# A change to a kernel

A Trainium2 kernel in Tile. Each change is traced through the code before it is run; then its result is given, and at the end why.

## The inputs

From the reference program:

~~~python
D_MODEL = 2048
BATCH = 1
SEQ = 256
DEPTH = 2
N_MIXERS = 2
N_CONV_LAYERS = (DEPTH + 1) // 2
N_DN_LAYERS = DEPTH // 2
CONV_KERNEL = 31
DN_HEAD_K = 128
DN_HEAD_V = 128
DN_NUM_K_HEADS = D_MODEL // DN_HEAD_K
DN_NUM_V_HEADS = 2 * DN_NUM_K_HEADS
DN_KEY_DIM = DN_NUM_K_HEADS * DN_HEAD_K
DN_VALUE_DIM = DN_NUM_V_HEADS * DN_HEAD_V
DN_QKV_DIM = 2 * DN_KEY_DIM + DN_VALUE_DIM
DN_IN_DIM = DN_QKV_DIM + DN_VALUE_DIM + 4 * DN_NUM_V_HEADS
DN_SHORT_CONV = 5
CHUNK = 64
FFN_HIDDEN = ((8 * D_MODEL // 3 + 255) // 256) * 256
RMS_EPS = 1e-6
LN_EPS = 1e-5
kernel_name = "hybrid_conformer_gdn_encoder"
~~~

The reference program's inputs, by name, type and shape:

~~~text
x: float32 [1, 256, 2048]
mix_norm: float32 [2, 2048]
ffn_norm: float32 [2, 2048]
final_norm: float32 [2048]
cv_w_pw1: float32 [1, 2048, 4096]
cv_b_pw1: float32 [1, 4096]
cv_w_dw: float32 [1, 31, 2048]
cv_b_dw: float32 [1, 2048]
cv_ln_g: float32 [1, 2048]
cv_ln_b: float32 [1, 2048]
cv_w_pw2: float32 [1, 2048, 2048]
cv_b_pw2: float32 [1, 2048]
dn_w_in: float32 [1, 2048, 12416]
dn_w_conv: float32 [1, 5, 8192]
dn_a_log: float32 [1, 2, 32]
dn_dt_bias: float32 [1, 2, 32]
dn_norm_w: float32 [1, 128]
dn_w_out: float32 [1, 4096, 2048]
ffn_w_gate_up: float32 [2, 2048, 11264]
ffn_w_down: float32 [2, 5632, 2048]
~~~

## The kernel

This version passes the check below. Parts that the changes do not touch are left out, as marked.

~~~python
from contextlib import ExitStack
import concourse.bass as bass
import concourse.tile as tile
from concourse import mybir
from concourse._compat import with_exitstack
F32 = mybir.dt.float32
F32R = mybir.dt.float32r
AF = mybir.ActivationFunctionType
ALU = mybir.AluOpType
AX = mybir.AxisListType
P = 128
S = 256
D = 2048
KD = D // P
FFN = 5632
KF = FFN // P
NKH = 16
NVH = 32
TAPS = 31
CK = 8
CS = 4
NEG = -1.0e30
PSB = {"lin": 3, "sum": 1, "a": 1, "b": 2, "g": 1}
HP = 550
OUT0 = 17
LAST = 2500
GATES = [4, 4, 2, 2, 2, 4, 3, 3, 4, 4]
FIRST = 4
SHIFTED = 6
NPE = [5] * 12 + [6, 6, 6, 9]
NPOOL = [11] * 12 + [11, 11, 11, 5]
NDIAG = 16
WP = 800
RAW = 3
HI = 4
XB = 6
PAR = {}
# ... lines 38 to 45 left out
NPAR = _n
CST = {}
NRES = PAR["wdw"]
_n = 0
for _name, _w in (
    ("ident", P), ("ones", P), ("le", P), ("ge", P), ("lt", P), ("gt", P), ("maskf", P), ("maskb", P),
    ("sel", 16), ("bmask", 4), ("fm", 1), ("bm", 1), ("sgn", 1), ("mhalf", 1),
    ("eps6", 1), ("eps5", 1),
):
    CST[_name] = _n
    _n += _w
NCST = _n
def fv(ap, off, *dims):
    return bass.AP(ap.tensor, ap.offset + off, [list(ap.ap[0]), *[list(d) for d in dims]])
class Trunk:
    def __init__(self, ctx, tc, x, par, cst, pw1, pw2, win, wout, gu, dn, out):
# ... lines 62 to 65 left out
        pool = lambda name, **kw: ctx.enter_context(tc.tile_pool(name=name, bufs=1, **kw))
# ... lines 67 to 70 left out
        self.ps = pool("psum", space=bass.MemoryType.PSUM)
        self.uid = 0
        self.pending = None
        self.ahead = self.more = None
        self.turn = False
        self.cst = self.cp.tile([P, NCST], F32, name="cst_sb")
        self.par = self.cp.tile([P, NRES], F32, name="par_sb")
        self.dram = pool("scratch", space=bass.MemoryType.DRAM)
        self.h_d = self.dram.tile([P, KD, S], F32, name="h_d")
    def new_h(self):
        self.hs = ExitStack()
        hp = self.hs.enter_context(self.tc.tile_pool(name=self.nm("resid"), bufs=1))
        self.h = [hp.tile([P, S], F32, tag=f"h{k}", name=self.nm(f"h{k}")) for k in range(KD)]
    def load_h(self, src, a=0, b=KD):
        for k in range(a, b):
            self.nc.sync.dma_start(self.h[k], src[:, k, :])
    def load_first(self, srcs):
        nc = self.nc
        raws = [self.raw_tile() for _ in range(2 * len(srcs))]
        part = lambda c, a, b: [
            nc.sync.dma_start(raws[c // CK * len(srcs) + i][:, (a + c % CK) * P : (b + c % CK) * P],
                              s[:, (c + a) * P : (c + b) * P]) for i, s in enumerate(srcs)]
        self.load_h(self.x, 0, 1)
        nc.scalar.dma_start(self.par, self.par_d[:, :NRES])
# ... lines 95 to 102 left out
    def free_h(self):
        self.hs.close()
    def nm(self, base):
        self.uid += 1
        return f"{base}_{self.uid}"
    def c(self, name, i=0, n=None):
        w = n if n is not None else 1
        return self.cst[:, CST[name] + i : CST[name] + i + w]
    def mat(self, name):
        return self.cst[:, CST[name] : CST[name] + P]
    def p(self, name, i=0):
        return self.par[:, PAR[name] + i : PAR[name] + i + 1]
    def raw_tile(self):
        self.turn = not self.turn
        pool = self.more if self.more is not None and self.turn else self.wp
        return pool.tile([P, CK * P], F32, tag="raw", bufs=RAW, name=self.nm("raw"))
    def raw_weights(self, src, k0, n):
        raw = self.raw_tile()
        self.nc.sync.dma_start(raw[:, : n * P], src[:, k0 * P : (k0 + n) * P])
        return raw
    def halves(self, raw, i, n, pool=None):
        nc = self.nc
        r = raw[:, i * P : (i + n) * P]
        hi, lo = ((pool or self.wp).tile([P, CS * P], F32R, tag=t, bufs=XB if pool else HI, name=self.nm(t))[:, : n * P]
                  for t in ("hi", "lo"))
        with self.tc.high_priority(WP):
            nc.scalar.copy(hi, r)
            nc.vector.tensor_tensor(lo, r, hi.bitcast(F32), op=ALU.subtract)
        return [(hi[:, x * P : (x + 1) * P], lo[:, x * P : (x + 1) * P]) for x in range(n)]
    def products(self, srcs, kt, acts, wide=False, tags=("lin",), pool=None, order=None):
        nc = self.nc
        order = order or range(kt)
        accs = [self.ps.tile([P, 512], F32, tag=t, bufs=PSB[t], name=self.nm("acc")) for t in tags]
        for k0 in range(0, kt, CK):
            n = min(CK, kt - k0)
            raws = self.ahead.pop(0) if self.ahead else [self.raw_weights(s, k0, n) for s in srcs]
            for i in range(0, n, CS):
                m = min(CS, n - i)
                ws = [self.halves(r, i, m, pool) for r in raws]
                for x in range(k0 + i, k0 + i + m):
                    k = order[x]
                    a = acts[k]
                    first, last = x == 0, x == kt - 1
                    for acc, w in zip(accs, ws):
                        hi, lo = w[k - k0 - i]
                        if wide:
                            if not first:
                                nc.tensor.matmul(acc[:, S:], lo, a[:, :S], start=False, stop=False)
                            nc.tensor.matmul(acc, hi, a, start=first, stop=last)
                            if first:
                                nc.tensor.matmul(acc[:, S:], lo, a[:, :S], start=False, stop=False)
                        else:
                            nc.tensor.matmul(acc[:, :S], hi, a[:, :S], start=first, stop=False)
                            nc.tensor.matmul(acc[:, :S], hi, a[:, S:], start=False, stop=False)
                            nc.tensor.matmul(acc[:, :S], lo, a[:, :S], start=False, stop=last)
        if self.pending is not None:
            with self.tc.high_priority(HP):
                self.rstd = self.pending()
            self.pending = None
        return [(acc[:, :S], acc[:, S:]) if wide else acc[:, :S] for acc in accs]
    def linear(self, src, kt, acts, wide=False):
        return self.products([src], kt, acts, wide)[0]
    def split(self, dst, src, eng=None):
        nc = self.nc
        nc.scalar.copy(dst[:, :S], src)
        (eng or nc.vector).tensor_tensor(dst[:, S:], src, dst[:, :S].bitcast(F32), op=ALU.subtract)
    def norm_begin(self):
        self.ss = self.sp.tile([P, S], F32, tag="ss", bufs=2, name=self.nm("ss"))
        self.ss_n = 0
        self.xs = [None] * KD
    def norm_tile(self, k, wname, wi, prep=True, first=None):
        nc = self.nc
        h = self.h[k]
        w = self.p(wname, wi + k)
        if prep:
            xs = self.xp.tile([P, 2 * S], F32R, tag=f"xs{k}", name=self.nm(f"xs{k}"))
            nc.scalar.activation(xs[:, :S], h, AF.Copy, scale=w)
            nc.vector.scalar_tensor_tensor(
                xs[:, S:], h, w, xs[:, :S].bitcast(F32), op0=ALU.mult, op1=ALU.subtract)
            self.xs[k] = xs
        sq = self.ss
        if self.ss_n:
            sq = (first or self.sp).tile([P, S], F32, tag="m" if first else "sq", bufs=4 if first else 1, name=self.nm("sq"))
        last = not prep and k == KD - 1
        if first:
            nc.scalar.activation(sq, h, AF.Square)
        else:
            (nc.vector if last else nc.gpsimd).tensor_tensor(sq, h, h, op=ALU.mult)
        self.rest = sq if last else None
        if last:
            self.warm(AF.Sqrt, self.ss)
        elif self.ss_n:
            (nc.vector if first else nc.gpsimd).tensor_tensor(self.ss, self.ss, sq, op=ALU.add)
        self.ss_n += 1
    def token_sum(self, *ts):
        acc = self.ps.tile([P, S], F32, tag="sum", bufs=PSB["sum"], name=self.nm("tsum"))
        for n, t in enumerate(ts):
            self.nc.tensor.matmul(acc, self.mat("ones"), t, start=(n == 0), stop=(n == len(ts) - 1))
        return acc
    def warm(self, func, after):
        t = self.sp.tile([P, 1], F32, tag="warm", bufs=1, name=self.nm("warm"))
        self.nc.scalar.activation(t, after[:, :1], func)
    def rsqrt(self, src, scale, eps, then=None, out=None):
        nc = self.nc
        r = self.sp.tile([P, S], F32, tag="rstd", bufs=2, name=self.nm("rstd"))
        nc.scalar.activation(r, src, AF.Sqrt, scale=scale, bias=eps)
        if then is not None:
            self.warm(then, r)
        out = r if out is None else out
        nc.vector.reciprocal(out, r)
        return out
    def norm_end(self):
        ss = [self.ss] if self.rest is None else [self.ss, self.rest]
        self.pending = lambda: self.rsqrt(self.token_sum(*ss), 1.0 / D, self.c("eps6"))
    def conv_module(self, next_norm):
# ... lines 218 to 220 left out
        with tc.tile_pool(name="conv", bufs=1, reuse_waits="tile") as cv:
# ... lines 222 to 227 left out
            new = lambda tag, bufs: cv.tile([P, S], F32, tag=tag, bufs=bufs, name=self.nm(tag))
            half = TAPS // 2
            wdw = cv.tile([P, KD * TAPS], F32, name="wdw")
            nc.sync.dma_start(wdw, self.par_d[:, NRES:])
            ups = []
            for i in range(4):
                up = cv.tile([P, S + 2 * half], F32, name=f"up{i}")
# ... lines 235 to 240 left out
            def add(key, t, n, last):
                if n == 0:
                    tag = "a" if key == "s1" else "sum"
                    sums[key] = self.ps.tile([P, S], F32, tag=tag, bufs=PSB[tag], name=self.nm(key))
                nc.tensor.matmul(sums[key], self.mat("ones"), t, start=(n == 0), stop=last)
            def second(j):
                d = us[j]
                if j < SHIFTED:
                    nc.gpsimd.tensor_tensor(d, d, shift, op=ALU.subtract)
                if j >= FIRST:
                    add("s1", d, j - FIRST, j == KD - 1)
                sq = new("lsq", 2)
                self.sq_done = nc.scalar.activation(sq, d, AF.Square)
                add("s2", sq, j, j == KD - 1)
                ds.append(d)
            for j in range(KD):
# ... lines 257 to 267 left out
                with tc.high_priority(LAST if j == KD - 1 else 0):
# ... lines 269 to 276 left out
                    if j == KD - 1:
                        own = self.ps.tile([P, S], F32, tag="b", bufs=PSB["b"], name=self.nm("own"))
                    diags = []
                    for t in range(2, 2 + npe):
                        g = cv.tile([P, P], F32, tag="diag", bufs=NDIAG, name=self.nm("diag"))
                        nc.scalar.activation(g, self.mat("ident"), AF.Copy, scale=w(t))
                        diags.append(g)
                    r = [self.ps.tile([P, S], F32, tag=g, bufs=PSB[g], name=self.nm("r")) for g in ("b", "g")]
# ... lines 285 to 323 left out
            known = nc.vector.scalar_tensor_tensor(var, sums["s2"], 1.0 / D, dq, op0=ALU.mult, op1=ALU.subtract)
            lr, ml = (self.ps.tile([P, S], F32, tag="b", bufs=PSB["b"], name=self.nm("ln")) for _ in range(2))
            self.rsqrt(var, 1.0, self.c("eps5"), AF.Silu, lr)
            order = range(KD)
            ys = [cv.tile([P, 2 * S], F32R, tag=f"y{j}", name=self.nm("y")) for j in order]
# ... lines 329 to 352 left out
    def ffn(self, layer, next_norm, prep=True, store=False):
        nc, tc, sp = self.nc, self.tc, self.sp
        xs = self.xs
        with tc.tile_pool(name=f"ffn{layer}", bufs=1, reuse_waits="tile") as fp:
            hid = []
            for j in range(KF):
                self.more = fp if j > 1 else None
                new = lambda tag: fp.tile([P, S], F32, tag=tag, bufs=2, name=self.nm(tag))
# ... lines 361 to 372 left out
                hs = fp.tile([P, 2 * S], F32R, tag=f"hs{j}", name=self.nm("hs"))
                self.split(hs, hf)
                hid.append(hs)
            self.norm_begin()
            for j in range(KD):
                for acc in self.linear(self.dn[layer, j], KF, hid, wide=True):
                    nc.vector.tensor_tensor(self.h[j], acc, self.h[j], op=ALU.add)
                if store:
                    nc.sync.dma_start(self.h_d[:, j, :], self.h[j])
                self.norm_tile(j, *next_norm, prep=prep)
            self.more = None
            self.norm_end()
    def deltanet(self, next_norm):
# ... lines 386 to 388 left out
        self.c_d = dram.tile([NVH, 2 * S], F32, name="c_d")
        self.rn_d = [dram.tile([4, S], F32, name=f"rn_d{g}") for g in range(NKH // 2)]
        self.a_d = [dram.tile([P, 1024], F32, name=f"a_d{v}") for v in range(NVH)]
        self.z_d = [dram.tile([P, S], F32, name=f"z_d{v}") for v in range(NVH)]
        self.y_d = [dram.tile([P, S], F32, name=f"y_d{v}") for v in range(NVH)]
        G = NKH // 2
        with (tc.tile_pool(name="dn0", bufs=1, reuse_waits="tile") as d0,
              tc.tile_pool(name="dn1", bufs=1, reuse_waits="tile") as d1):
            self.d0, self.d1 = d0, d1
            self.dn_setup()
            self.dn_gates()
            pb, rt, xd = {}, {}, {}
            gate = 0
            for p in range(G + 2):
                if p < G:
                    qk, rt[p] = self.dn_qk(p)
                if p >= 2:
                    v = [self.dn_v(4 * (p - 2) + i) for i in range(4)]
                    with tc.high_priority(HP):
                        on = self.dn_heads(p - 2, v, rt.pop(p - 2), pb.pop(p - 2))
                if p < G:
                    with tc.high_priority(HP):
                        xd[p] = self.dn_front(p, qk)
                        if p % 2:
                            inv = self.dn_lanes((xd[p - 1], xd[p]))
                            for x in range(2):
                                pb[p - 1 + x] = self.dn_inverse(x, xd.pop(p - 1 + x), *inv)
                for _ in range(GATES[p]):
                    self.dn_gate(gate)
                    gate += 1
                if p >= 2:
                    for i in range(4):
                        self.dn_out(4 * (p - 2) + i, on[i])
        self.new_h()
        self.load_h(self.h_d)
        with (tc.tile_pool(name="out0", bufs=1, reuse_waits="tile") as o0,
              tc.tile_pool(name="out1", bufs=1, reuse_waits="tile") as o1):
            ys = []
            for v in range(NVH):
                y = o0.tile([P, S], F32, tag="y", bufs=4, name=self.nm("y"))
                nc.sync.dma_start(y, self.y_d[v])
                t = (o0 if v < OUT0 else o1).tile([P, 2 * S], F32R, tag=f"ys{v}", name=self.nm("ys"))
                self.split(t, y)
                ys.append(t)
            self.norm_begin()
            first = self.products(self.wout[:2], NVH, ys, wide=True, tags=("lin", "lin"))
            for j in range(KD):
                for acc in first[j] if j < 2 else self.linear(self.wout[j], NVH, ys, wide=True):
                    nc.vector.tensor_tensor(self.h[j], acc, self.h[j], op=ALU.add)
                self.norm_tile(j, *next_norm)
            self.norm_end()
    DN = {
        "t": (S, 2), "u": (S, 2), "th": (S, 2), "s2": (S, 3), "qk": (S, 4), "hq": (S, 1), "rb": (2 * S, 1), "kk": (4 * P, 1), "kq": (4 * P, 1),
        "cb": (2 * S, 2), "e": (768, 2), "am": (1024, 2), "ar": (1024, 2), "zr": (S, 1), "xd": (16 * P, 2),
        "w0": (1024, 1), "w1": (1024, 1), "pd": (1024, 2), "F": (256, 2), "pb": (16 * P, 2), "z32": (8 * P, 1), "z64": (8 * P, 1), "bl": (8 * 64, 1),
        "w1s": (S, 2), "w2s": (S, 2), "rx": (S, 2), "ot": (S, 4), "on": (S, 4), "v": (S, 5),
        "stk": (1024, 1), "tri": (1024, 1), "na": (1, 1), "nwh": (1, 1), "dg": (128, 1), "cr": (64, 1),
        "os": (8, 2), "rn": (P, 1), "rt": (8, 3), "rs": (S, 1),
    }
    EARLY = {"stk", "tri", "z32", "z64", "bl", "xd", "w0", "w1", "pd", "F", "cb", "e", "am", "kk", "kq", "rb", "qk", "rn", "rs"}
    def d(self, tag, rows=P):
        n, bufs = self.DN[tag]
        pool = self.d0 if tag in self.EARLY else self.d1
        return pool.tile([rows, n], F32, tag=tag, bufs=bufs, name=self.nm(tag))
    def pst(self, tag, rows=P):
        n, bufs = S if tag in ("b", "sum") else 4 * P, PSB[tag]
        return self.ps.tile([rows, n], F32, tag=tag, bufs=bufs, name=self.nm("ps" + tag))
    def dn_setup(self):
        nc = self.nc
        self.S, self.T = self.d("stk"), self.d("tri")
        self.z32, self.z64, self.bl, self.pb = self.d("z32"), self.d("z64"), self.d("bl"), [self.d("pb"), self.d("pb")]
        for t in (self.z32, self.z64, self.bl, *self.pb):
            nc.gpsimd.memset(t, 0.0)
        nc.gpsimd.memset(self.S, 0.0)
        nc.gpsimd.memset(self.T, 0.0)
        nc.gpsimd.memset(fv(self.T, 0, (33, 32)), 1.0)
        self.na, self.nwh = self.d("na"), self.d("nwh")
        nc.scalar.activation(self.na, self.p("alog"), AF.Exp)
        nc.vector.tensor_scalar(self.na, self.na, -1.0, None, op0=ALU.mult)
        nc.vector.tensor_scalar(self.nwh, self.p("nw"), 0.5, None, op0=ALU.mult)
    def dn_gates(self):
        nc = self.nc
        V = nc.vector
        acc = self.linear(self.win[96], KD, self.xs)
        y, e, r, s, m, q = self.d("t"), self.d("u"), self.d("th"), self.d("s2"), self.d("th"), self.d("s2")
        V.tensor_tensor(y, acc, self.rstd, op=ALU.mult)
        V.tensor_scalar(y, y, self.c("sgn"), self.p("dtb"), op0=ALU.mult, op1=ALU.add)
        V.scalar_tensor_tensor(e, y, -1.0, y, op0=ALU.mult, op1=ALU.max)
        nc.scalar.activation(e, e, AF.Exp, scale=-1.0)
        V.tensor_scalar(m, y, 0.0, None, op0=ALU.max)
        V.tensor_scalar(r, e, 2.0, None, op0=ALU.add)
        V.reciprocal(r, r)
        V.tensor_tensor(s, e, r, op=ALU.mult)
        V.tensor_tensor(q, s, s, op=ALU.mult)
        V.tensor_scalar(r, q, 1.0 / 15, None, op0=ALU.mult)
        for d in (13, 11, 9, 7, 5, 3):
            V.scalar_tensor_tensor(r, r, 1.0 / d, q, op0=ALU.add, op1=ALU.mult)
        V.scalar_tensor_tensor(r, r, 1.0, s, op0=ALU.add, op1=ALU.mult)
        V.scalar_tensor_tensor(m, r, 2.0, m, op0=ALU.mult, op1=ALU.add)
        V.tensor_scalar(m, m, self.na, None, op0=ALU.mult)
        tp = self.pst("b")
        for b in range(2):
            nc.tensor.transpose(tp[:, b * P : (b + 1) * P], m[:, b * P : (b + 1) * P], self.mat("ident"))
        gt = self.d("v")
        nc.scalar.copy(gt, tp)
        gt = gt.rearrange("p (b r) -> p b r", b=2)
        mats = (self.mat("le"), self.mat("ge"))
        ct = self.pst("b")
        for d in range(2):
            c0 = 64 + 32 * d
            for b in range(2):
                nc.tensor.matmul(ct[:, 64 * d + 32 * b : 64 * d + 32 * b + 32], mats[d], gt[:, b, c0 : c0 + 32],
                                 start=True, stop=True)
            nc.tensor.matmul(ct[:, 128 + 32 * d : 160 + 32 * d], self.mat("lt" if d else "gt"),
                             gt[:, d, c0 : c0 + 32], start=True, stop=True)
        self.dg = self.d("dg").rearrange("p (d b v) -> p d b v", d=2, b=2)
        self.cr = self.d("cr").rearrange("p (d v) -> p d v", d=2)
        for d in range(2):
            V.scalar_tensor_tensor(self.dg[:, d], ct[:, 64 * d : 64 * d + 64].rearrange("p (b v) -> p b v", b=2),
                                   -1.0, gt[:, :, 32 * d : 32 * d + 32], op0=ALU.mult, op1=ALU.add)
            V.tensor_tensor(self.cr[:, d], ct[:, 128 + 32 * d : 160 + 32 * d], gt[:, d, 32 * d : 32 * d + 32],
                            op=ALU.add)
        cf = self.pst("a", 32)
        for d in range(2):
            for b in range(2):
                nc.tensor.matmul(cf[:, (2 * d + b) * P : (2 * d + b + 1) * P], gt[:, b, 64 + 32 * d : 96 + 32 * d],
                                 mats[d], start=True, stop=True)
        cs = self.d("cb", 32)
        nc.scalar.copy(cs, cf)
        nc.sync.dma_start(self.c_d, cs)
    def short_conv(self, n):
        nc = self.nc
        acc = self.linear(self.win[n], KD, self.xs)
        t, u = self.d("t"), self.d("u")
        w = lambda i: self.p("wcv", n * 5 + i)
        nc.vector.tensor_tensor(t, acc, self.rstd, op=ALU.mult)
        nc.scalar.activation(u, t, AF.Copy, scale=w(2))
        for i in (0, 1, 3, 4):
            s = i - 2
            lo, hi = max(0, -s), S - max(0, s)
            nc.vector.scalar_tensor_tensor(
                u[:, lo:hi], t[:, lo + s : hi + s], w(i), u[:, lo:hi], op0=ALU.mult, op1=ALU.add)
        return self.silu2(u, "s2" if n >= 2 * NKH else "qk")
    def silu2(self, u, tag):
        nc = self.nc
        th, s2 = self.d("th"), self.d(tag)
        nc.scalar.activation(th, u, AF.Tanh, scale=0.5)
        nc.vector.scalar_tensor_tensor(s2, th, 1.0, u, op0=ALU.add, op1=ALU.mult)
        return s2
    def dn_qk(self, g):
        nc = self.nc
        act = []
        ss = self.pst("sum")
        for r in range(4):
            s2 = self.short_conv((r % 2) * NKH + 2 * g + r // 2)
            sq = self.d("th")
            nc.scalar.activation(sq, s2, AF.Square)
            nc.tensor.matmul(ss[:4], self.c("sel", 4 * r, 4), sq, start=(r == 0), stop=(r == 3))
            act.append(s2)
        rs = self.d("rs", 4)
        nc.scalar.copy(rs, ss[:4])
        tp = self.pst("sum")
        for b in range(2):
            nc.tensor.transpose(tp[:, 4 * b : 4 * b + 4], rs[:, b * P : (b + 1) * P], self.mat("ident")[:4, :4])
        rt = self.d("rt")
        nc.vector.tensor_scalar(rt, tp[:, :8], 4e-6, None, op0=ALU.add)
        nc.gpsimd.tensor_tensor(rt, rt, self.c("mhalf").broadcast_to([P, 8]), op=ALU.pow)
        nc.tensor.transpose(tp[:8, P:], rt, self.mat("ident"))
        rn = self.d("rn", 8)
        nc.scalar.copy(rn, tp[:8, P:])
        for b in range(2):
            nc.sync.dma_start(self.rn_d[g][:, b * P : (b + 1) * P], rn[4 * b : 4 * b + 4])
        rb = self.d("rb")
        keys = self.rn_d[g].rearrange("(h r) s -> r h s", r=2)[1]
        nc.sync.dma_start(rb.rearrange("p (r s) -> p r s", r=2), keys.partition_broadcast(P))
        for r in range(2):
            k = act[2 * r + 1]
            nc.vector.tensor_tensor(k, k, rb[:, r * S : (r + 1) * S], op=ALU.mult)
        return act, rt
    def dn_front(self, g, qk):
        nc = self.nc
        xd = self.d("xd")
        for h in range(2):
            q, k = qk[2 * h], qk[2 * h + 1]
            grams = []
            for x, tag in ((k, "kk"), (q, "kq")):
                ga = self.pst("g")
                for i, (a, b) in enumerate(((0, 1), (0, 0), (1, 1), (1, 0))):
                    nc.tensor.matmul(ga[:, i * P : (i + 1) * P], k[:, a * P : (a + 1) * P], x[:, b * P : (b + 1) * P],
                                     start=True, stop=True)
                gs = self.d(tag)
                nc.scalar.activation(gs, ga, AF.Copy, scale=1.0 if x is k else P ** -0.5)
                grams.append(gs)
            for w in range(2):
                i = 2 * h + w
                v = 4 * g + i
                cbt = self.d("cb")
                nc.sync.dma_start(cbt, self.c_d[v].partition_broadcast(P))
                cb = cbt.rearrange("p (d b i) -> p d b i", d=2, b=2)
                et = self.d("e")
                e = et.rearrange("p (d b i) -> p d b i", d=2, b=3)
                nc.scalar.activation(e[:, 0, 0, :], cb[:, 0, 1, :], AF.Exp, bias=self.cr[:, 0, v : v + 1])
                nc.scalar.activation(e[:, 1, 2, :], cb[:, 1, 0, :], AF.Exp, bias=self.cr[:, 1, v : v + 1])
                for d, mk in ((0, "maskf"), (1, "maskb")):
                    m = self.mat(mk)
                    nc.vector.tensor_tensor(cb[:, d], cb[:, d], fv(m, 0, (0, 2), (1, P)), op=ALU.add)
                    for b in range(2):
                        nc.scalar.activation(e[:, d, b + 1 - d, :], cb[:, d, b, :], AF.Exp,
                                             bias=self.dg[:, d, b, v : v + 1])
                ef = et.rearrange("p (d c) -> p d c", d=2)
                a = self.d("am")
                nc.vector.tensor_tensor(fv(a, 768, (P, 2), (1, P)), fv(grams[0], 0, (384, 2), (1, P)),
                                        fv(et, 0, (640, 2), (1, P)), op=ALU.mult)
                nc.vector.tensor_tensor(fv(xd, i * 2 * P, (8 * P, 2), (1, 2 * P)), fv(grams[0], P, (0, 2), (1, 2 * P)),
                                        fv(et, P, (2 * P, 2), (1, 2 * P)), op=ALU.mult)
                nc.vector.tensor_tensor(fv(a, 0, (384, 2), (1, 384)), fv(grams[1], 0, (P, 2), (1, 384)), ef,
                                        op=ALU.mult)
                nc.sync.dma_start(self.a_d[v], a)
        return xd
    def dn_lanes(self, xds):
        nc = self.nc
        V, S, T = nc.vector, self.S, self.T
        for x, xd in enumerate(xds):
            for q in range(4):
                pr = slice(32 * q, 32 * q + 32)
                for d in range(2):
                    blocks = fv(xd[pr], d * 8 * P + 32 * q, (2 * P, 4), (P, 2), (1, 32))
                    nc.scalar.activation(fv(S[pr], 16 * x + 2 * d, (4, 4), (1, 2), (32, 32)), blocks, AF.Copy, scale=-1.0)
        tr = lambda x: fv(x, 0, (1, 32), (32, 32))
        nt = lambda x: fv(x, 0, (32, 32), (1, 32))
        fm, bm = self.c("fm"), self.c("bm")
        L, tm = self.d("w0"), self.d("w1")
        V.transpose(L, S)
        nc.scalar.activation(nt(tm), tr(L), AF.Copy, scale=bm)
        V.scalar_tensor_tensor(L, L, fm, tm, op0=ALU.mult, op1=ALU.add)
        at = lambda r, c: c * 32 + r
        V.tensor_copy(fv(T, at(0, 1), (66, 16)), fv(L, at(0, 1), (66, 16)))
        F = self.d("F")
        f = lambda j, i, *d: fv(F, 2 * j + i, (4, 8), *d)
        pj = lambda x, r, c, *d: fv(x, at(r, c), (132, 8), *d)
        t0 = fv(F, 64, (2, 8), (1, 2))
        V.tensor_tensor(t0, pj(T, 0, 1, (0, 2)), pj(L, 1, 2, (32, 2)), op=ALU.mult)
        V.tensor_tensor(f(0, 0, (2, 2)), t0, pj(L, 0, 2, (32, 2)), op=ALU.add)
        V.tensor_copy(f(0, 1, (2, 2)), pj(L, 1, 2, (32, 2)))
        V.tensor_copy(pj(T, 0, 2, (1, 2)), f(0, 0, (1, 2)))
        V.tensor_tensor(t0, f(0, 0, (1, 2)), pj(T, 2, 3, (0, 2)), op=ALU.mult)
        V.tensor_tensor(pj(T, 0, 3, (1, 2)), f(1, 0, (1, 2)), t0, op=ALU.add)
        for s in (4, 8, 16):
            for p in range(16 // s):
                b = 2 * s * p
                F = self.d("F")
                for i0 in range(0, s, 4):
                    n = s - i0
                    x = fv(self.d("pd"), 0, (4 * n, s), (n, 4), (1, n))
                    V.tensor_tensor(x, fv(T, at(b + i0, b + i0), (0, s), (1, 4), (32, n)),
                                    fv(L, at(b + i0, b + s), (32, s), (0, 4), (1, n)), op=ALU.mult)
                    V.tensor_reduce(fv(F, i0, (s, s), (1, 4)), x, op=ALU.add, axis=AX.X)
                for j0 in range(0, s, 4):
                    n = j0 + 4
                    x = fv(self.d("pd"), 0, (s * n, 4), (n, s), (1, n))
                    V.tensor_tensor(x, fv(F, 0, (0, 4), (1, s), (s, n)),
                                    fv(T, at(b + s, b + s + j0), (32, 4), (0, s), (1, n)), op=ALU.mult)
                    V.tensor_reduce(fv(T, at(b, b + s + j0), (32, 4), (1, s)), x, op=ALU.add, axis=AX.X)
        tm = self.d("w1")
        nc.scalar.activation(nt(tm), tr(T), AF.Copy, scale=bm)
        V.scalar_tensor_tensor(tm, T, fm, tm, op0=ALU.mult, op1=ALU.add)
        tb, tt = self.d("w0"), self.d("pd")
        V.transpose(tb, tm)
        V.transpose(nt(tt), tr(tm))
        return tt, tb
    def dn_inverse(self, x, xd, tt, tb):
        nc = self.nc
        V, A = nc.vector, nc.scalar
        z32, z64, bl, pb = self.z32, self.z64, self.bl, self.pb[x]
        rows = lambda a, n: slice(32 * a, 32 * (a + n))
        copy = lambda dst, src: A.copy(dst, src)
        blocks = lambda t, r, c, n: fv(t[r], c, (P, 8), (1, n))
        pbv = lambda r, d, c, n, i=0, k=4: fv(pb[r], (4 * i + 2 * d) * P + c, (4 * P, k), (P, 2), (1, n))
        ts = lambda t, r, d: fv(t[r], 16 * x + 2 * d, (4, 4), (1, 2), (32, 32))
        both = lambda t, e: fv(t, 16 * x + 4 * (e // 2) + e % 2, (2, 2), (32, 32))
        for q in range(4):
            r, d, c = rows(q, 1), q % 2, 32 * (q ^ 1)
            A.activation(blocks(z32, r, c, 32), fv(xd[r], d * 8 * P + c, (P, 8), (1, 32)), AF.Copy, scale=-1.0)
        for d in range(2):
            r, c = rows(2 * d, 2), 64 * (1 - d)
            A.activation(blocks(z64, r, c, 64), fv(xd[r], d * 8 * P + c, (P, 8), (1, 64)), AF.Copy, scale=-1.0)
        for q in range(4):
            r = rows(q, 1)
            copy(fv(pb[r], 32 * q, (P, 16), (1, 32)), fv(tb[r], 16 * x, (1, 16), (32, 32)))
            copy(fv(bl[r], 32 * (q % 2), (2 * 64, 4), (64, 2), (1, 32)), ts(tt, r, q // 2))
        def each(lhs, rhs, n, es=range(8)):
            o = self.pst("a")
            for m, e in enumerate(es):
                nc.tensor.matmul(o[:, m * n : (m + 1) * n], lhs[:, e * P : (e + 1) * P], rhs(e), start=True, stop=True)
            return o
        o = each(z32, lambda e: both(tt, e), 64)
        for q in range(4):
            r = rows(q, 1)
            A.copy(blocks(z32, r, 32 * (q ^ 1), 32), fv(o[r], 32 * (1 - q % 2), (64, 8), (1, 32)))
        o = each(z32, lambda e: both(tb, e), 64)
        for q in range(4):
            r, d = rows(q, 1), q % 2
            V.tensor_copy(pbv(r, d, 32 * (q ^ 1), 32), fv(o[r], 32 * d, (128, 4), (64, 2), (1, 32)))
        for d in range(2):
            V.transpose(fv(bl[rows(1 + d, 1)], 32 * d, (64, 8), (1, 32)), fv(o[rows(3 * d, 1)], 32 * d, (64, 8), (1, 32)))
        o = each(z64, lambda e: bl[:, e * 64 : (e + 1) * 64], 64)
        for d in range(2):
            r = rows(2 * d, 2)
            A.copy(blocks(z64, r, 64 * (1 - d), 64), fv(o[r], 0, (64, 8), (1, 64)))
        for h in range(2):
            o = each(z64, lambda e: fv(pb, (4 * (e // 2) + e % 2) * P + 64, (2 * P - 64, 2), (1, 64)), P, range(4 * h, 4 * h + 4))
            for d in range(2):
                r = rows(2 * d, 2)
                V.tensor_copy(pbv(r, d, 64 * (1 - d), 64, 2 * h, 2), fv(o[r], 64 * d, (2 * P, 2), (P, 2), (1, 64)))
        return pb
    def dn_heads(self, g, vs, rt, pb):
        nc = self.nc
        blk = lambda t, m: t[:, m * P : (m + 1) * P]
        ot, os = [], self.d("os")
        for i in range(4):
            v = vs[i]
            inv = lambda m: blk(pb, 4 * i + m)
            ar = self.d("ar")
            nc.sync.dma_start(ar, self.a_d[4 * g + i])
            w1, w2, rx = self.d("w1s"), self.d("w2s"), self.d("rx")
            def two(dst, terms):
                o = self.pst("b")
                for b, (l, r) in enumerate(terms):
                    nc.tensor.matmul(blk(o, b), l, r, start=True, stop=True)
                return o
            nc.scalar.copy(w1, two(w1, ((inv(0), blk(v, 0)), (inv(3), blk(v, 1)))))
            o = two(rx, ((blk(ar, 7), blk(w1, 1)), (blk(ar, 6), blk(w1, 0))))
            nc.vector.tensor_tensor(rx, v, o[:, :S], op=ALU.subtract)
            nc.scalar.copy(w2, two(w2, ((inv(2), blk(rx, 0)), (inv(1), blk(rx, 1)))))
            fa, ba, fb, bb = blk(w1, 0), blk(w2, 0), blk(w2, 1), blk(w1, 1)
            o = self.pst("b")
            for b, terms in ((0, ((1, fa), (3, ba), (5, bb))), (1, ((0, fa), (2, fb), (4, bb)))):
                for n, (l, r) in enumerate(terms):
                    nc.tensor.matmul(blk(o, b), blk(ar, l), r, start=(n == 0), stop=(n == 2))
            t = self.d("ot")
            nc.scalar.copy(t, o[:, :S])
            sq = self.d("hq")
            for b in range(2):
                nc.scalar.activation(blk(sq, b), blk(t, b), AF.Square, accum_out=os[:, 2 * i + b : 2 * i + b + 1])
            ot.append(t)
        osv, rq = fv(os, 0, (4, 2), (2, 2), (1, 2)), fv(rt, 0, (2, 2), (0, 2), (4, 2))
        nc.vector.tensor_tensor(osv, osv, rq, op=ALU.mult)
        nc.vector.tensor_tensor(osv, osv, rq, op=ALU.mult)
        nc.vector.tensor_scalar(os, os, 1.0 / P, self.c("eps6"), op0=ALU.mult, op1=ALU.add)
        nc.gpsimd.tensor_tensor(os, os, self.c("mhalf").broadcast_to([P, 8]), op=ALU.pow)
        nc.vector.tensor_tensor(osv, osv, rq, op=ALU.mult)
        on = []
        for i in range(4):
            tp = self.pst("b")
            for b in range(2):
                s = os[:, 2 * i + b : 2 * i + b + 1]
                nc.scalar.activation(blk(ot[i], b), blk(ot[i], b), AF.Copy, scale=s)
                nc.tensor.transpose(blk(tp, b), blk(ot[i], b), self.mat("ident"))
            t = self.d("on")
            nc.scalar.activation(t, tp, AF.Copy, scale=self.nwh)
            on.append(t)
        return on
    def dn_v(self, n):
        nc = self.nc
        s2 = self.short_conv(2 * NKH + n)
        tp = self.pst("sum")
        for b in range(2):
            nc.tensor.transpose(tp[:, b * P : (b + 1) * P], s2[:, b * P : (b + 1) * P], self.mat("ident"))
        v = self.d("v")
        nc.scalar.activation(v, tp, AF.Copy, scale=0.5)
        return v
    def dn_gate(self, n):
        nc = self.nc
        acc = self.linear(self.win[64 + n], KD, self.xs)
        z = self.d("t")
        nc.vector.tensor_tensor(z, acc, self.rstd, op=ALU.mult)
        nc.sync.dma_start(self.z_d[n], self.silu2(z, "s2"))
    def dn_out(self, n, on):
        nc = self.nc
        z = self.d("zr")
        nc.sync.dma_start(z, self.z_d[n])
        nc.vector.tensor_tensor(z, on, z, op=ALU.mult)
        nc.sync.dma_start(self.y_d[n], z)
    def finish(self):
        nc = self.nc
        for k in range(KD):
            nc.scalar.activation(self.h[k], self.h[k], AF.Copy, scale=self.p("finn", k))
        rstd = self.pending()
        for k in range(KD):
            o = self.h[k]
            (nc.gpsimd if k % 3 == 1 else nc.vector).tensor_tensor(o, o, rstd, op=ALU.mult)
            (nc.sync if k % 2 else nc.scalar).dma_start(self.out[:, k, :], o)
        self.free_h()
@with_exitstack
def trunk_kernel(ctx: ExitStack, tc: tile.TileContext, x, par, cst, pw1, pw2, win, wout, gu, dn, out):
    t = Trunk(ctx, tc, x, par, cst, pw1, pw2, win, wout, gu, dn, out)
    t.conv_module(("ffnn", 0))
    t.ffn(0, ("mixn", KD), store=True)
    t.deltanet(("ffnn", KD))
    t.ffn(1, ("finn", 0), prep=False)
    t.finish()
def constants():
# ... lines 791 to 808 left out
    put("sel", np.tile(np.eye(4, dtype=np.float32).reshape(1, 16), (P, 1)))
# ... lines 810 to 817 left out
    z64 = np.zeros((64,), np.float32)
# ... lines 819 to 827 left out
    blk = lambda w: np.ascontiguousarray(
        w.reshape(w.shape[0] // P, P, w.shape[1] // P, P).transpose(2, 1, 0, 3)).reshape(w.shape[1] // P, P, -1)
# ... lines 830 to 840 left out
def kernel(**inputs):
# ... lines 842 to 846 left out
    args = [
        nc.dram_tensor(f"in_{n}", a.shape, mybir.dt.from_np(a.dtype), kind="ExternalInput").ap()
        for n, a in arrays.items()
    ]
    args.append(nc.dram_tensor("out_0", (P, KD, S), F32, kind="ExternalOutput").ap())
# ... lines 852 to 857 left out
~~~

## The check

Each version is built for the chip and then run in the instruction-level simulator with its race detector on. The run must end, and the outputs must be finite and agree with the reference within bounds. A version can fail by a data race, a semaphore race, a deadlock, NaN or inf, wrong values, a read of memory that it has not written, or a refusal by the build. The simulator fills memory that was never written with NaN and refuses most reads of bytes that still belong to an earlier tile. Tile gives a tile its slot at its first write; tiles of one tag take their slots in the order in which the code first writes them, while other ready work may be reordered; a deadlock over slots is found when the kernel is built. The race detector takes semaphore waits and drains, with what follows from them, as order. Queue order serves between TensorE's matmuls and transposes, except in the row-tile case below; on another engine it does not order a compute instruction's write after an earlier compute instruction's read, whatever the distance. It also counts as data races, when nothing orders them, two engines on one PSUM bank and 32-partition quadrant, reads included; two matmuls from different row tiles of one tiling mode into one bank and quadrant; and two Pool instructions in which different Q7 cores both read or both write the same 16 partitions, the cores being counted from each operand's start partition. A wait on an engine's compute instruction covers its earlier compute instructions. Most reads of SBUF or PSUM bytes last written under another tensor's name are refused, padding included.

## Change 1, to the kernel above

~~~diff
--- before.py
+++ after.py
@@ -24,7 +24,11 @@
 HP = 550
 OUT0 = 17
 LAST = 2500
-GATES = [4, 4, 2, 2, 2, 4, 3, 3, 4, 4]
+ORDER = "q0 zzz q1 zzzzzzzz q2 v0 q3 v1 zzz q4 v2 q5 v3 zzz q6 v4 q7 v5 zzz v6 zzzz v7 zzzzzzzz".split()
+LAG = 6
+STEP = 3
+LANES = 44
+CHAIN = 1200
 FIRST = 4
 SHIFTED = 6
 NPE = [5] * 12 + [6, 6, 6, 9]
@@ -71,6 +75,7 @@
         self.ps = pool("psum", space=bass.MemoryType.PSUM)
         self.uid = 0
         self.pending = None
+        self.tasks = None
         self.ahead = self.more = None
         self.turn = False
         self.cst = self.cp.tile([P, NCST], F32, name="cst_sb")
@@ -155,11 +160,25 @@
                             nc.tensor.matmul(acc[:, :S], hi, a[:, :S], start=first, stop=False)
                             nc.tensor.matmul(acc[:, :S], hi, a[:, S:], start=False, stop=False)
                             nc.tensor.matmul(acc[:, :S], lo, a[:, :S], start=False, stop=last)
+                if self.tasks is not None:
+                    self.step()
         if self.pending is not None:
             with self.tc.high_priority(HP):
                 self.rstd = self.pending()
             self.pending = None
         return [(acc[:, :S], acc[:, S:]) if wide else acc[:, :S] for acc in accs]
+    def spawn(self, task):
+        self.tasks.append([self.now, task])
+    def step(self):
+        self.now += 1
+        for t in list(self.tasks):
+            if t[0] <= self.now:
+                with self.tc.high_priority(CHAIN):
+                    n = next(t[1], None)
+                if n is None:
+                    self.tasks.remove(t)
+                else:
+                    t[0] = self.now + n
     def linear(self, src, kt, acts, wide=False):
         return self.products([src], kt, acts, wide)[0]
     def split(self, dst, src, eng=None):
@@ -397,28 +416,25 @@
             self.d0, self.d1 = d0, d1
             self.dn_setup()
             self.dn_gates()
-            pb, rt, xd = {}, {}, {}
-            gate = 0
-            for p in range(G + 2):
-                if p < G:
-                    qk, rt[p] = self.dn_qk(p)
-                if p >= 2:
-                    v = [self.dn_v(4 * (p - 2) + i) for i in range(4)]
-                    with tc.high_priority(HP):
-                        on = self.dn_heads(p - 2, v, rt.pop(p - 2), pb.pop(p - 2))
-                if p < G:
-                    with tc.high_priority(HP):
-                        xd[p] = self.dn_front(p, qk)
-                        if p % 2:
-                            inv = self.dn_lanes((xd[p - 1], xd[p]))
-                            for x in range(2):
-                                pb[p - 1 + x] = self.dn_inverse(x, xd.pop(p - 1 + x), *inv)
-                for _ in range(GATES[p]):
-                    self.dn_gate(gate)
-                    gate += 1
-                if p >= 2:
-                    for i in range(4):
-                        self.dn_out(4 * (p - 2) + i, on[i])
+            with tc.manual_schedule(engines={mybir.EngineType.PE}):
+                self.tasks, self.now = [], 0
+                self.v, self.gated, self.inv, self.rt, self.heads_done = {}, 0, {}, {}, [False] * G
+                xd = {}
+                for what in ORDER:
+                    n = int(what[1:]) if what[0] in "qv" else 0
+                    if what[0] == "q":
+                        self.dn_qk(n, xd)
+                    elif what[0] == "v":
+                        for i in range(4 * n, 4 * n + 4):
+                            self.dn_v(i)
+                        self.spawn(self.dn_heads(n))
+                    else:
+                        for _ in what:
+                            self.dn_gate(self.gated)
+                            self.gated += 1
+                while self.tasks:
+                    self.step()
+                self.tasks = None
         self.new_h()
         self.load_h(self.h_d)
         with (tc.tile_pool(name="out0", bufs=1, reuse_waits="tile") as o0,
@@ -438,14 +454,14 @@
                 self.norm_tile(j, *next_norm)
             self.norm_end()
     DN = {
-        "t": (S, 2), "u": (S, 2), "th": (S, 2), "s2": (S, 3), "qk": (S, 4), "hq": (S, 1), "rb": (2 * S, 1), "kk": (4 * P, 1), "kq": (4 * P, 1),
+        "t": (S, 2), "u": (S, 2), "th": (S, 2), "s2": (S, 3), "qk": (S, 4), "sq": (S, 2), "rb": (2 * S, 1), "kk": (4 * P, 1), "kq": (4 * P, 1),
         "cb": (2 * S, 2), "e": (768, 2), "am": (1024, 2), "ar": (1024, 2), "zr": (S, 1), "xd": (16 * P, 2),
         "w0": (1024, 1), "w1": (1024, 1), "pd": (1024, 2), "F": (256, 2), "pb": (16 * P, 2), "z32": (8 * P, 1), "z64": (8 * P, 1), "bl": (8 * 64, 1),
-        "w1s": (S, 2), "w2s": (S, 2), "rx": (S, 2), "ot": (S, 4), "on": (S, 4), "v": (S, 5),
+        "w1s": (S, 2), "w2s": (S, 2), "rx": (S, 2), "ot": (S, 4), "on": (S, 2), "v": (S, 5),
         "stk": (1024, 1), "tri": (1024, 1), "na": (1, 1), "nwh": (1, 1), "dg": (128, 1), "cr": (64, 1),
-        "os": (8, 2), "rn": (P, 1), "rt": (8, 3), "rs": (S, 1),
+        "os": (8, 2), "rn": (P, 1), "rt": (8, 4), "rs": (S, 1),
     }
-    EARLY = {"stk", "tri", "z32", "z64", "bl", "xd", "w0", "w1", "pd", "F", "cb", "e", "am", "kk", "kq", "rb", "qk", "rn", "rs"}
+    EARLY = {"stk", "tri", "z32", "z64", "bl", "xd", "w0", "w1", "pd", "F", "cb", "e", "am", "kk", "kq", "rb", "qk", "rn", "rs", "sq"}
     def d(self, tag, rows=P):
         n, bufs = self.DN[tag]
         pool = self.d0 if tag in self.EARLY else self.d1
@@ -535,24 +551,36 @@
         nc.scalar.activation(th, u, AF.Tanh, scale=0.5)
         nc.vector.scalar_tensor_tensor(s2, th, 1.0, u, op0=ALU.add, op1=ALU.mult)
         return s2
-    def dn_qk(self, g):
-        nc = self.nc
-        act = []
-        ss = self.pst("sum")
+    def dn_qk(self, g, xd):
+        nc = self.nc
+        act, sqs = [], []
+        self.spawn(self.dn_norm(g, act, sqs, xd))
         for r in range(4):
             s2 = self.short_conv((r % 2) * NKH + 2 * g + r // 2)
-            sq = self.d("th")
+            sq = self.d("sq")
             nc.scalar.activation(sq, s2, AF.Square)
-            nc.tensor.matmul(ss[:4], self.c("sel", 4 * r, 4), sq, start=(r == 0), stop=(r == 3))
             act.append(s2)
+            sqs.append((self.now, sq))
+    def dn_norm(self, g, act, sqs, xd):
+        nc = self.nc
+        ss = None
+        for r in range(4):
+            while len(sqs) <= r or self.now < sqs[r][0] + LAG:
+                yield 1
+            if r == 0:
+                ss = self.pst("sum")
+            nc.tensor.matmul(ss[:4], self.c("sel", 4 * r, 4), sqs[r][1], start=(r == 0), stop=(r == 3))
         rs = self.d("rs", 4)
         nc.scalar.copy(rs, ss[:4])
+        yield STEP
         tp = self.pst("sum")
         for b in range(2):
             nc.tensor.transpose(tp[:, 4 * b : 4 * b + 4], rs[:, b * P : (b + 1) * P], self.mat("ident")[:4, :4])
         rt = self.d("rt")
+        self.rt[g] = rt
         nc.vector.tensor_scalar(rt, tp[:, :8], 4e-6, None, op0=ALU.add)
         nc.gpsimd.tensor_tensor(rt, rt, self.c("mhalf").broadcast_to([P, 8]), op=ALU.pow)
+        yield STEP
         nc.tensor.transpose(tp[:8, P:], rt, self.mat("ident"))
         rn = self.d("rn", 8)
         nc.scalar.copy(rn, tp[:8, P:])
@@ -564,10 +592,18 @@
         for r in range(2):
             k = act[2 * r + 1]
             nc.vector.tensor_tensor(k, k, rb[:, r * S : (r + 1) * S], op=ALU.mult)
-        return act, rt
-    def dn_front(self, g, qk):
-        nc = self.nc
-        xd = self.d("xd")
+        yield LAG
+        yield from self.dn_front(g, act, xd)
+        if g % 2:
+            xds = [xd.pop(g - 1), xd.pop(g)]
+            inv = self.dn_lanes(xds)
+            yield LANES
+            for x in range(2):
+                yield from self.dn_inverse(x, xds[x], *inv)
+                self.inv[g - 1 + x] = self.pb[x]
+    def dn_front(self, g, qk, xds):
+        nc = self.nc
+        xd = xds[g] = self.d("xd")
         for h in range(2):
             q, k = qk[2 * h], qk[2 * h + 1]
             grams = []
@@ -579,6 +615,7 @@
                 gs = self.d(tag)
                 nc.scalar.activation(gs, ga, AF.Copy, scale=1.0 if x is k else P ** -0.5)
                 grams.append(gs)
+                yield 2
             for w in range(2):
                 i = 2 * h + w
                 v = 4 * g + i
@@ -604,7 +641,6 @@
                 nc.vector.tensor_tensor(fv(a, 0, (384, 2), (1, 384)), fv(grams[1], 0, (P, 2), (1, 384)), ef,
                                         op=ALU.mult)
                 nc.sync.dma_start(self.a_d[v], a)
-        return xd
     def dn_lanes(self, xds):
         nc = self.nc
         V, S, T = nc.vector, self.S, self.T
@@ -681,45 +717,55 @@
             for m, e in enumerate(es):
                 nc.tensor.matmul(o[:, m * n : (m + 1) * n], lhs[:, e * P : (e + 1) * P], rhs(e), start=True, stop=True)
             return o
+        yield 0
         o = each(z32, lambda e: both(tt, e), 64)
         for q in range(4):
             r = rows(q, 1)
             A.copy(blocks(z32, r, 32 * (q ^ 1), 32), fv(o[r], 32 * (1 - q % 2), (64, 8), (1, 32)))
+        yield STEP
         o = each(z32, lambda e: both(tb, e), 64)
         for q in range(4):
             r, d = rows(q, 1), q % 2
             V.tensor_copy(pbv(r, d, 32 * (q ^ 1), 32), fv(o[r], 32 * d, (128, 4), (64, 2), (1, 32)))
         for d in range(2):
             V.transpose(fv(bl[rows(1 + d, 1)], 32 * d, (64, 8), (1, 32)), fv(o[rows(3 * d, 1)], 32 * d, (64, 8), (1, 32)))
+        yield STEP + 1
         o = each(z64, lambda e: bl[:, e * 64 : (e + 1) * 64], 64)
         for d in range(2):
             r = rows(2 * d, 2)
             A.copy(blocks(z64, r, 64 * (1 - d), 64), fv(o[r], 0, (64, 8), (1, 64)))
+        yield STEP
         for h in range(2):
             o = each(z64, lambda e: fv(pb, (4 * (e // 2) + e % 2) * P + 64, (2 * P - 64, 2), (1, 64)), P, range(4 * h, 4 * h + 4))
             for d in range(2):
                 r = rows(2 * d, 2)
                 V.tensor_copy(pbv(r, d, 64 * (1 - d), 64, 2 * h, 2), fv(o[r], 64 * d, (2 * P, 2), (P, 2), (1, 64)))
-        return pb
-    def dn_heads(self, g, vs, rt, pb):
+            yield STEP
+    def dn_heads(self, g):
         nc = self.nc
         blk = lambda t, m: t[:, m * P : (m + 1) * P]
-        ot, os = [], self.d("os")
-        for i in range(4):
-            v = vs[i]
+        while g not in self.inv or (g and not self.heads_done[g - 1]) or any(4 * g + i not in self.v for i in range(4)):
+            yield 1
+        pb, rt = self.inv.pop(g), self.rt.pop(g)
+        ot, os = [None] * 4, self.d("os")
+        def two(terms):
+            o = self.pst("b")
+            for b, (l, r) in enumerate(terms):
+                nc.tensor.matmul(blk(o, b), l, r, start=True, stop=True)
+            return o
+        def head(i):
+            v = self.v.pop(4 * g + i)
             inv = lambda m: blk(pb, 4 * i + m)
             ar = self.d("ar")
             nc.sync.dma_start(ar, self.a_d[4 * g + i])
             w1, w2, rx = self.d("w1s"), self.d("w2s"), self.d("rx")
-            def two(dst, terms):
-                o = self.pst("b")
-                for b, (l, r) in enumerate(terms):
-                    nc.tensor.matmul(blk(o, b), l, r, start=True, stop=True)
-                return o
-            nc.scalar.copy(w1, two(w1, ((inv(0), blk(v, 0)), (inv(3), blk(v, 1)))))
-            o = two(rx, ((blk(ar, 7), blk(w1, 1)), (blk(ar, 6), blk(w1, 0))))
+            nc.scalar.copy(w1, two(((inv(0), blk(v, 0)), (inv(3), blk(v, 1)))))
+            yield
+            o = two(((blk(ar, 7), blk(w1, 1)), (blk(ar, 6), blk(w1, 0))))
             nc.vector.tensor_tensor(rx, v, o[:, :S], op=ALU.subtract)
-            nc.scalar.copy(w2, two(w2, ((inv(2), blk(rx, 0)), (inv(1), blk(rx, 1)))))
+            yield
+            nc.scalar.copy(w2, two(((inv(2), blk(rx, 0)), (inv(1), blk(rx, 1)))))
+            yield
             fa, ba, fb, bb = blk(w1, 0), blk(w2, 0), blk(w2, 1), blk(w1, 1)
             o = self.pst("b")
             for b, terms in ((0, ((1, fa), (3, ba), (5, bb))), (1, ((0, fa), (2, fb), (4, bb)))):
@@ -727,48 +773,55 @@
                     nc.tensor.matmul(blk(o, b), blk(ar, l), r, start=(n == 0), stop=(n == 2))
             t = self.d("ot")
             nc.scalar.copy(t, o[:, :S])
-            sq = self.d("hq")
             for b in range(2):
-                nc.scalar.activation(blk(sq, b), blk(t, b), AF.Square, accum_out=os[:, 2 * i + b : 2 * i + b + 1])
-            ot.append(t)
+                nc.scalar.activation(blk(o, b), blk(t, b), AF.Square, accum_out=os[:, 2 * i + b : 2 * i + b + 1])
+            ot[i] = t
+            yield
+        for h in range(2):
+            for _ in zip(head(2 * h), head(2 * h + 1)):
+                yield STEP
+        self.heads_done[g] = True
         osv, rq = fv(os, 0, (4, 2), (2, 2), (1, 2)), fv(rt, 0, (2, 2), (0, 2), (4, 2))
         nc.vector.tensor_tensor(osv, osv, rq, op=ALU.mult)
         nc.vector.tensor_tensor(osv, osv, rq, op=ALU.mult)
         nc.vector.tensor_scalar(os, os, 1.0 / P, self.c("eps6"), op0=ALU.mult, op1=ALU.add)
         nc.gpsimd.tensor_tensor(os, os, self.c("mhalf").broadcast_to([P, 8]), op=ALU.pow)
         nc.vector.tensor_tensor(osv, osv, rq, op=ALU.mult)
-        on = []
         for i in range(4):
+            for b in range(2):
+                nc.scalar.activation(blk(ot[i], b), blk(ot[i], b), AF.Copy, scale=os[:, 2 * i + b : 2 * i + b + 1])
+        yield STEP + 1
+        for i in range(4):
+            while self.gated <= 4 * g + i:
+                yield 1
             tp = self.pst("b")
             for b in range(2):
-                s = os[:, 2 * i + b : 2 * i + b + 1]
-                nc.scalar.activation(blk(ot[i], b), blk(ot[i], b), AF.Copy, scale=s)
                 nc.tensor.transpose(blk(tp, b), blk(ot[i], b), self.mat("ident"))
-            t = self.d("on")
-            nc.scalar.activation(t, tp, AF.Copy, scale=self.nwh)
-            on.append(t)
-        return on
+            on = self.d("on")
+            nc.scalar.activation(on, tp, AF.Copy, scale=self.nwh)
+            z = self.d("zr")
+            nc.sync.dma_start(z, self.z_d[4 * g + i])
+            nc.vector.tensor_tensor(z, on, z, op=ALU.mult)
+            nc.sync.dma_start(self.y_d[4 * g + i], z)
+            yield 1
     def dn_v(self, n):
-        nc = self.nc
-        s2 = self.short_conv(2 * NKH + n)
-        tp = self.pst("sum")
+        self.spawn(self.dn_turn(n, self.short_conv(2 * NKH + n), self.now + LAG))
+    def dn_turn(self, n, s2, at):
+        nc = self.nc
+        while self.now < at:
+            yield 1
+        tp = self.pst("g")
         for b in range(2):
             nc.tensor.transpose(tp[:, b * P : (b + 1) * P], s2[:, b * P : (b + 1) * P], self.mat("ident"))
         v = self.d("v")
-        nc.scalar.activation(v, tp, AF.Copy, scale=0.5)
-        return v
+        nc.scalar.activation(v, tp[:, :S], AF.Copy, scale=0.5)
+        self.v[n] = v
     def dn_gate(self, n):
         nc = self.nc
         acc = self.linear(self.win[64 + n], KD, self.xs)
         z = self.d("t")
         nc.vector.tensor_tensor(z, acc, self.rstd, op=ALU.mult)
         nc.sync.dma_start(self.z_d[n], self.silu2(z, "s2"))
-    def dn_out(self, n, on):
-        nc = self.nc
-        z = self.d("zr")
-        nc.sync.dma_start(z, self.z_d[n])
-        nc.vector.tensor_tensor(z, on, z, op=ALU.mult)
-        nc.sync.dma_start(self.y_d[n], z)
     def finish(self):
         nc = self.nc
         for k in range(KD):
~~~

### Trace

1. The diff, hunk by hunk.
 - Constants: `GATES` goes; `ORDER`, `LAG = 6`, `STEP = 3`, `LANES = 44`, `CHAIN = 1200` come.
 - `__init__`: `self.tasks = None`.
 - `products`: one `self.step()` per group of CS = 4 k-tiles; new `spawn`, `step`.
 - `deltanet`: the loop over p is replaced by tasks under `manual_schedule(engines={PE})`.
 - `DN`: "hq" goes, "sq" has 2, "on" 4 to 2, "rt" 3 to 4; "v" stays 5, "xd" 2.
 - `dn_qk`/`dn_norm`/`dn_front`: generators, PSUM tags "sum" and "g".
 - `dn_inverse`: yields between PSUM "a" tiles; `pb` is written in place.
 - `dn_heads`: pairs of heads, squares written into the PSUM tile `o`, output part merged in.
 - `dn_v`/`dn_turn`: the transpose moves from PSUM "sum" to "g", 6 steps late. `dn_out` is removed.

2. Clock. `kt` is 16, so `range(0, 16, 8)` times `range(0, 8, 4)` gives 4 steps per linear; q and v items take 16 each, a z takes 4. The z characters add up to 3+8+3+3+3+4+8 = 32, matching 32 gates. Intervals: q0 0–16, q1 28–44, q2 76–92, v0 92–108, q3 108–124, v1 124–140, q4 152–168, v2 168–184, q5 184–200, v3 200–216, zzz 216–228. `dn_gates` runs before `self.tasks` becomes a list, so it takes no step, and its linear consumes `pending`.

3. `dn_norm` spawned at time s: squares are appended at s+4, 8, 12, 16, so the four "sel" matmuls come at s+10, 14, 18, 22. Transposes follow at s+25 and s+28, `yield LAG` leads to s+34. `dn_front` makes its "g" tiles at s+34 (k, h=0), s+36 (q, h=0), s+38 (k, h=1), s+40 (q, h=1), and ends at s+42. For odd g, `yield LANES` leads to s+86, `yield 0` to s+87, then s+90, 94, 97, 100, and `self.inv[g-1]` is set at s+103; `self.inv[g]` follows at s+120.

4. Are `pb` tiles overwritten before the heads have read them? With s = 28, inv[0] is at 131 and inv[1] at 148. `dn_heads(0)` starts at 131 (its v tiles are ready by 114), has stages at 131, 134, 137, 140, then 143, 146, 149, 152, and sets `heads_done[0]` at 155. `dn_heads(1)` runs from 155 to 179. The next inverse (s = 108) first writes pb[0] at 194 and pb[1] at 211. Both are later in program order, so Tile records the write-after-read. This closes.

5. Is "xd" with two slots enough? xd4 is first written at 152+38 = 190, while xd2 is last read at 194, by `A.activation(blocks(z64, ...), fv(xd[r], ...))`. The write on VectorE must wait. Those ScalarE reads need xd2 and the old readers of z32/z64, which were inverse matmuls before 148. No PE instruction after 190 stands in their way, and only PE is put under the manual schedule. The wait can be met.

6. "v" slots, first groups. `dn_turn` writes v[n] six steps after its linear: v0–v3 at 102, 106, 110, 114; v4–v7 at 134, 138, 142, 146. Last reader of a v is `nc.vector.tensor_tensor(rx, v, o[:, :S], ...)` in stage 2: v0, v1 at 134; v2, v3 at 146. v7 needs v2's slot at 146, and `dn_heads(0)`, spawned at 108, stands before `dn_turn(7)`, spawned at 140, in the task list. The reader is emitted first, by a margin of zero steps.

7. "v" slots, middle groups. `dn_heads(1)` releases v4, v5 at 158 and v6, v7 at 170. v8–v11 come at 178, 182, 186, 190 and fit. inv[2] is set at 108+103 = 211, so `dn_heads(2)` has stage 1 at 211, stage 2 at 214, 217, 220, then for heads 2 and 3 stage 1 at 223 and stage 2 at 226. Its v8, v9 are released at 214; v10, v11 only at 226. v12–v15 are written at 210, 214, 218, 222. Live just before v15: v10, v11, v12, v13, v14, five tiles in five slots (`"v": (S, 5)`). `dn_heads(3)` cannot free v12 earlier, as it waits on `heads_done[2]`. Thus the ScalarE copy `nc.scalar.activation(v, tp[:, :S], AF.Copy, scale=0.5)` for v15 must wait for the subtraction emitted at 226.

8. Does that late copy hold up PE? Its source is `tp = self.pst("g")`, and `PSB["g"]` is 1. `dn_norm(5)` was spawned at 184, so its "g" tiles come at 218, 220, 222 and 224. At 222 it stands before `dn_turn(15)` in the list (216), so the order of "g" tiles is: gram k of h=1, then `tp` of v15, then gram q of h=1 at 224. The first matmul of the gram at 224 needs the slot of `tp`, which is freed only after the v15 copy.

9. Can PE pass over the gram at 224? Under `manual_schedule(engines={PE})`, whose name and argument put PE in the written order, the stage 2 matmuls at 226, `two(((blk(ar, 7), blk(w1, 1)), (blk(ar, 6), blk(w1, 0))))`, stand behind it. The circle is: gram at 224 waits for the "g" slot; the slot waits for the v15 copy; the copy waits for v10 or v11 to be released; that release needs `rx` from `o` of 226; those matmuls wait behind 224. Reordering on ScalarE or VectorE opens none of these edges. The inner definition of the manual schedule is not printed, which is the one assumption here.

10. Check of the arithmetic: v15's linear is the last of v3, ending at 216, and `self.now + LAG` is evaluated after `short_conv`, giving 222. The second gram of h=1 for g=5 is 184+22+3+3+6+2+2+2 = 224. Head stage 2 for i=2 is 211 + 5·3 = 226. The order 222 < 224 < 226 stands.

11. Remaining places. `o` as output of Square: ScalarE may write fp32 to PSUM, and the copy into `t` came first on the same tile, which Tile tracks. "rt" with 4 slots: groups 0–3 are held at most together until a heads task ends; rt4 is written at 152+25 = 177, and rt0 is last read at 155. The gate reads `self.z_d[4 * g + i]` wait on `self.gated`. "on" with 2 slots is consumed at once by the z product.

12. Weighing: races on tracked tiles are ordered by Tile, and no unwritten read was found. The slot circle of steps 7 to 9 holds on every schedule that keeps PE in written order, and is met during the build. Forecast: a deadlock over the "v" and "g" slots at v15.

Verdict before the run: it deadlocks (chance of passing: 7 in 100).

### Result

The version deadlocked.

~~~text
DeadlockException: Deadlock detected!
Tile zr_4055_19495 (needed by I-19496, InstDMACopy from kernel.py::803) is waiting for a slot of tag 'zr' of pool 'dn1' (bufs=1); all of that tag's slots are held by zr_4050_19470.
Tile ar_4019_19354 (needed by I-19355, InstDMACopy from kernel.py::760) is waiting for a slot of tag 'ar' of pool 'dn1' (bufs=2); all of that tag's slots are held by ar_3910_18888, ar_3915_18897.
Tile v_3906_18868 (needed by I-18869, InstActivation from kernel.py::817) is waiting for a slot of tag 'v' of pool 'dn1' (bufs=5); all of that tag's slots are held by v_3693_17766, v_3721_17900, v_3818_18435, v_3851_18584, v_3874_18701.
Tile e_4218_20243 (needed by I-20244, InstActivation from kernel.py::627) is waiting for a slot of tag 'e' of pool 'dn0' (bufs=2); all of that tag's slots are held by e_3937_18988, e_3940_19004.
Tile psg_3922_18922 (needed by I-18923, InstMatmult from kernel.py::613) is waiting for a slot of tag 'g' of pool 'psum' (bufs=1); all of that tag's slots are held by psg_3905_18865.
Tile cb_4245_20389 (needed by I-20390, InstDMACopy from kernel.py::623) is waiting for a slot of tag 'cb' of pool 'dn0' (bufs=2); all of that tag's slots are held by cb_4217_20241, cb_4220_20257.
Tile raw_4015_19322 (needed by I-19323, InstDMACopy from kernel.py::126) is waiting for a slot of tag 'raw' of pool 'weights' (bufs=3); all of that tag's slots are held by raw_3988_19175, raw_3995_19217, raw_4010_19288.
Tile hi_3989_19177 (needed by I-19179, InstTensorCopy from kernel.py::134) is waiting for a slot of tag 'hi' of pool 'weights' (bufs=4); all of that tag's slots are held by hi_3929_18939, hi_3932_18962, hi_3980_19135, hi_3982_19151.
If the tiles on a line above must be live at the same time, raise bufs= for their tag or give some of them another tag.
  line 905, in kernel: with tile.TileContext(nc, schedule_with_timeline_sim=True) as tc:
~~~

## Trying a fix

Steps 7 to 9 found it: v_3906 is v15, with all five `v` slots held, and psg_3922 is the gram at 224, waiting for psg_3905. The same slip recurs at v23 and v29 to v31, so `dn_turn` must wait for a released slot.

~~~diff
--- before.py
+++ after.py
@@ -418,5 +418,5 @@
             self.dn_gates()
             with tc.manual_schedule(engines={mybir.EngineType.PE}):
-                self.tasks, self.now = [], 0
+                self.tasks, self.now, self.held = [], 0, 0
                 self.v, self.gated, self.inv, self.rt, self.heads_done = {}, 0, {}, {}, [False] * G
                 xd = {}
@@ -764,4 +764,5 @@
             o = two(((blk(ar, 7), blk(w1, 1)), (blk(ar, 6), blk(w1, 0))))
             nc.vector.tensor_tensor(rx, v, o[:, :S], op=ALU.subtract)
+            self.held -= 1
             yield
             nc.scalar.copy(w2, two(((inv(2), blk(rx, 0)), (inv(1), blk(rx, 1)))))
@@ -809,6 +810,7 @@
     def dn_turn(self, n, s2, at):
         nc = self.nc
-        while self.now < at:
+        while self.now < at or self.held >= self.DN["v"][1]:
             yield 1
+        self.held += 1
         tp = self.pst("g")
         for b in range(2):
~~~

v15 moves to 226, behind the subtractions that release v10 and v11 and behind the gram at 224; v23 moves to 302. v29 and v30 move to 366, v31 to 378, before `dn_heads(7)` at 387. No space is added. The new risk is `s2`: v29 to v31 hold its three slots until 366, but two `t` slots and three `lin` slots carry the four gates begun by then. A later hidden slot fault remains possible. Chance of passing: 77 in 100.

The patched version passed the check.

The run confirms that the build goes through and the results agree, though the patched version was not run on a chip. The patch cures the fault: each turn now comes after the subtraction that frees its slot. It gives up the fixed `LAG` for v15, v23 and v29 to v31, delaying v31 by 20 steps. The waits at v23 and v29 to v31 rest on arithmetic alone. Another place is the count in `"v": (S, 5)`.

## Why change 1 failed

A tile takes its tag's slot in written order, as the check states. PE keeps written order too, which is read from `tc.manual_schedule(engines={mybir.EngineType.PE})` and fits the message. An instruction ahead on PE must then not need what a later one frees. Before the change, `dn_heads` was written in full before the next group's `dn_v`, the transposes used "sum", and PE work could be reordered.

On a chip. The build stops while the instructions are being ordered, so no program exists and nothing reaches a chip.

The trace in hindsight. The forecast was right, and by the true cause: steps 7 to 9 decided it, and step 10 has the right order, 222, 224, 226. Step 9 rested on an assumption it named, that the manual schedule keeps PE in written order; the message fits it. Step 1 wrongly lists `dn_qk` among the generators: it has no `yield`, runs at once and spawns `dn_norm`; the later steps treat it rightly. The close margin of step 6, v7 at 146, is not where the build stopped. The trace stopped at v15; by the same count v23 and v29 to v31 also run out of "v" slots, and the patched version, which waits at each of them, passed.

To carry over. When a change fixes one engine's order by a manual schedule and spreads producers and consumers over step counts, lay the first writes and last reads of each small tag on one time line, through to the last group, and check that no instruction placed ahead of the releasing one on that engine waits for a slot that the release must free.
